# A change to a kernel

A Trainium2 kernel in Tile for eight cores. Each change is traced through the code before it is run; then its result is given, and at the end why.

## The inputs

From the reference program:

~~~python
D_MODEL = 1024
BATCH = 1
SEQ = 1024
DEPTH = 1
N_META = 16
EPS = 1e-6
MLA_HEADS = 8
Q_LORA_RANK = 384
KV_LORA_RANK = 256
QK_NOPE_DIM = 128
QK_ROPE_DIM = 64
V_HEAD_DIM = 128
MLA_WIDTH = MLA_HEADS * V_HEAD_DIM
ROPE_THETA = 10000.0
Q_BLOCK = 128
HGRN_KEY_DIM = 128
HGRN_HEADS = D_MODEL // HGRN_KEY_DIM
HGRN_VAL_DIM = D_MODEL // HGRN_HEADS
HGRN_K_WIDTH = HGRN_HEADS * HGRN_KEY_DIM
HGRN_V_WIDTH = HGRN_HEADS * HGRN_VAL_DIM
CHUNK = 64
SUB_CHUNK = 16
N_SUB = CHUNK // SUB_CHUNK
HGRN_PAD = CHUNK - N_META
D_FF = -(-8 * D_MODEL // (3 * 256)) * 256
IN_SIZES = [Q_LORA_RANK, KV_LORA_RANK, QK_ROPE_DIM,
            HGRN_K_WIDTH, HGRN_K_WIDTH, HGRN_K_WIDTH, HGRN_V_WIDTH, HGRN_V_WIDTH,
            D_MODEL, D_MODEL]
IN_WIDTH = int(sum(IN_SIZES))
IN_SPLIT = [int(v) for v in np.cumsum(IN_SIZES)[:-1]]
kernel_name = "hybrid_mla_hgrn2_gated_encoder"
_drawn_inputs = setup_float32
def setup_float32(seed: int = 0) -> dict:
    key = jax.random.key(0)
    ks = jax.random.split(key, 20)
    f32 = jnp.float32
    nrm = lambda k, shape, fan_in: jax.random.normal(k, shape, f32) * fan_in ** -0.5
    gain = lambda k, shape: 1.0 + 0.02 * jax.random.normal(k, shape, f32)
    return {
        "x": jax.random.normal(ks[0], (BATCH, SEQ, D_MODEL), f32),
        "meta_tokens": jax.random.normal(ks[1], (N_META, D_MODEL), f32),
        "g_mix_pre": gain(ks[2], (DEPTH, D_MODEL)),
        "w_in": nrm(ks[3], (DEPTH, D_MODEL, IN_WIDTH), D_MODEL),
        "g_cq": gain(ks[4], (DEPTH, Q_LORA_RANK)),
        "g_ckv": gain(ks[5], (DEPTH, KV_LORA_RANK)),
        "w_uq": nrm(ks[6], (DEPTH, Q_LORA_RANK, MLA_HEADS * (QK_NOPE_DIM + QK_ROPE_DIM)), Q_LORA_RANK),
        "w_ukv": nrm(ks[7], (DEPTH, KV_LORA_RANK, MLA_HEADS * (QK_NOPE_DIM + V_HEAD_DIM)), KV_LORA_RANK),
        "lb_logits": 0.1 * jax.random.normal(ks[8], (DEPTH + 1, 2, HGRN_K_WIDTH), f32),
        "g_hgrn": gain(ks[9], (DEPTH, HGRN_VAL_DIM)),
        "w_o": nrm(ks[10], (DEPTH, D_MODEL, D_MODEL), D_MODEL),
        "g_mix_post": gain(ks[11], (DEPTH, D_MODEL)),
        "g_ffn_pre": gain(ks[12], (DEPTH, D_MODEL)),
        "w_gate": nrm(ks[13], (DEPTH, D_MODEL, D_FF), D_MODEL),
        "w_up": nrm(ks[14], (DEPTH, D_MODEL, D_FF), D_MODEL),
        "w_down": nrm(ks[15], (DEPTH, D_FF, D_MODEL), D_FF),
        "g_ffn_post": gain(ks[16], (DEPTH, D_MODEL)),
    }
def setup_float32(seed=0):
    import zlib
    import numpy as np
    out = dict(_drawn_inputs(seed))
    spreads = {}
    factors = {'meta_tokens': 2.798,
     'g_cq': 8.0,
     'g_ckv': 8.0,
     'lb_logits': 22.475,
     'g_hgrn': 25.128,
     'g_mix_post': 3.428,
     'g_ffn_pre': 3.474,
     'g_ffn_post': 17.473}
    for name, (base, spread) in spreads.items():
        noise = np.random.default_rng([zlib.crc32(name.encode()), seed]).standard_normal(out[name].shape)
        drawn = base * np.exp(spread * noise) if base else spread * noise
        out[name] = __import__('jax').numpy.asarray(drawn.astype(out[name].dtype))
    for name, factor in factors.items():
        out[name] = (out[name] * factor).astype(out[name].dtype)
    return out
def setup_inputs():
    return {k: jnp.asarray(v).astype(jnp.bfloat16) for k, v in setup_float32(0).items()}
~~~

## The kernel

This version passes the check below. Parts that the changes do not touch are left out, as marked.

~~~python
import numpy as np
import concourse.bass as bass
from concourse import mybir
from concourse.kernels.custom_comms.mesh import (
    tile_mesh_allgather_device,
    tile_mesh_alltoall_device,
)
from concourse.libnrt import (
    PhysicalAddress,
    get_dma_mask_from_physical,
    logical_to_physical_core_id,
)
BF = mybir.dt.bfloat16
F32 = mybir.dt.float32
U8 = mybir.dt.uint8
HF = mybir.dt.float16
AF = mybir.ActivationFunctionType
OP = mybir.AluOpType
AX = mybir.AxisListType
GROUPS = [list(range(8))]
L, T, M = 1040, 1024, 16
D = 1024
DFF = 2816
EPS = 1e-6
NJ = 8
SCALE = 192.0 ** -0.5
ALL = ("core_a", "core_b", "hbm")
def input_shard_spec():
    return {"w_uq": (None, None, ALL), "w_ukv": (None, None, ALL), "lb_logits": (None, None, ALL)}
def _tables():
    inv = 10000.0 ** (-np.arange(0, 64, 2, dtype=np.float32) / 64)
    ang = np.arange(L, dtype=np.float32)[:, None] * inv[None, :].astype(np.float32)
    cos, sin = np.cos(ang).T, np.sin(ang).T
    return np.concatenate([cos, cos, -sin, sin], axis=0).astype(np.float32)
def _bytes(shape, dt):
    n = int(np.prod(shape[1:])) * {BF: 2, HF: 2, F32: 4, U8: 1}[dt]
    return (n + 31) // 32 * 32
class Region:
    def __init__(self, pool, base, limit, name):
        self.pool, self.off, self.end, self.name = pool, base, base + limit, name
    def __call__(self, name, shape, dt):
        n = _bytes(shape, dt)
        assert self.off + n <= self.end, (self.name, name, self.off + n - self.end)
        t = self.pool.tile(list(shape), dt, name=name, tag=name, offset=self.off)
        self.off += n
        return t
def kernel(tc, ins, outs):
    nc = tc.nc
    V, S, G, PE, SY = nc.vector, nc.scalar, nc.gpsimd, nc.tensor, nc.sync
    pid = nc.partition_id()
    x = ins["x"][0]
    w_in = ins["w_in"][0]
    out = outs[0]
    rope_t = nc.inline_tensor(_tables(), name="rope_tab")
    import ml_dtypes
    bf = ml_dtypes.bfloat16
    ident_d = nc.inline_tensor(np.eye(128, dtype=bf), name="ident_tab")
    fold = np.zeros((128, 128), dtype=bf)
    fold[np.arange(64), np.arange(64)] = 1
    fold[64 + np.arange(64), np.arange(64)] = 1
    fold_d = nc.inline_tensor(fold, name="fold_tab")
    sidx, tidx = np.arange(128)[:, None], np.arange(128)[None, :]
    same = (sidx // 32) == (tidx // 32)
    mf = np.tile((same & (sidx <= tidx)).astype(np.uint8), (1, 4))
    mb = np.tile((same & (sidx >= tidx)).astype(np.uint8), (1, 4))
    mask_d = nc.inline_tensor(np.concatenate([mf, mb], axis=1), name="mask_tab")
    with tc.sbuf_pool(name="ar", bufs=1) as pool, tc.psum_pool(name="ps", bufs=1) as psp:
        E0, E_N = 0, 63488
        H0, H_N = E0 + E_N, 53000 // 32 * 32
        R0, R_N = H0 + H_N, 45056
        C0 = R0 + R_N
        RE = Region(pool, E0, E_N, "E")
        RH = Region(pool, H0, H_N, "H")
        RR = Region(pool, R0, R_N, "R")
        RC = Region(pool, C0, 212800 - C0, "C")
        turn = {"big": 0, "sml": 0}
        def bank(name, shape, dt, b):
            return psp.tile(list(shape), dt, name=name, tag=name, offset=2048 * b)
        def big(name):
            turn["big"] += 1
            return bank(name, [128, 1024], F32, 2 * (turn["big"] % 3))
        def sml(name, shape, dt):
            turn["sml"] += 1
            return bank(name, shape, dt, 6 + turn["sml"] % 2)
        xt = [None] * NJ
        def load_x(eng, j, n):
            t = RE("x%d" % j, [128, n, 1024], BF)
            eng.dma_start(t[:], x[j * 128:(j + n) * 128, :].rearrange("(b p) d -> p b d", p=128))
            for i in range(n):
                xt[j + i] = t[:, i, :]
        ident = RC("ident", [128, 128], BF)
        vecs = RC("vecs", [12, 128], BF)
        mhalf = RC("mhalf", [128, 8], F32)
        V.memset(mhalf[:], -0.5)
        mtry = RC("mtry", [128, 1], F32)
        V.memset(mtry[:], 1.0)
        G.tensor_tensor(mtry[:], mtry[:], mhalf[:, 0:1], OP.pow)
        spn_off = RC.off
        spn = RC("spn", [128, 256], BF)
        V.memset(spn[:], 1.0)
        epsc = RC("epsc", [128, 1], F32)
        V.memset(epsc[:], EPS)
        sqw = RC("sqw", [128, 1], F32)
        phalf = RC("phalf", [128, 1], F32)
        V.memset(phalf[:], 0.5)
        meta_x = RE("meta_x", [128, 1024], BF)
        G.memset(meta_x[:], 0.0)
        load_x(SY, 0, 1)
        S.dma_start(ident[:], ident_d[:, :])
        S.dma_start(vecs[0:8, :], ins["g_mix_pre"][0].rearrange("(k p) -> k p", p=128))
        warm = RC("warm", [128, 1], F32)
        S.activation(warm[:], mhalf[:, 0:1], AF.Sigmoid)
        load_x(SY, 1, 1)
        SY.dma_start(vecs[8:12, :], ins["lb_logits"].rearrange("l d w -> (l d) w"))
        load_x(SY, 2, 2)
        load_x(SY, 4, 2)
        load_x(SY, 6, 2)
        SY.dma_start(meta_x[0:16, :], ins["meta_tokens"][:, :])
        hnT = RE("hnT", [128, 8, L], HF)
        wh = RE("wh", [128, 8, 7 * 128], BF)
        w7 = w_in[:, 704:704 + 7168].rearrange("(k p) (s c) -> p k s c", p=128, s=7)
        wc_off = RE.off - E0
        wc = RE("wc", [128, 8, 768], BF)
        def load_head(s):
            SY.dma_start(wh[:, :, s * 128:(s + 1) * 128], w7[:, :, s, bass.ds(pid * 128, 128)])
        for s in (1, 2, 0):
            load_head(s)
        SY.dma_start(wc[:, :, 0:704], w_in[:, 0:704].rearrange("(k p) c -> p k c", p=128))
        vec2 = RC("vec2", [13, 128], BF)
        SY.dma_start(vec2[0:3, :], ins["g_cq"][0].rearrange("(k p) -> k p", p=128))
        SY.dma_start(vec2[3:5, :], ins["g_ckv"][0].rearrange("(k p) -> k p", p=128))
        SY.dma_start(vec2[5:13, :], ins["g_ffn_pre"][0].rearrange("(k p) -> k p", p=128))
        rk = RR("rk", [128, 144], F32)
        SY.dma_start(rk[:, 0:128], rope_t[:, bass.ds(pid * 128 + M, 128)])
        SY.dma_start(rk[:, 128:144], rope_t[:, 0:16])
        foldT = RC("fold", [128, 128], BF)
        SY.dma_start(foldT[:], fold_d[:, :])
        for s in (3, 4, 5, 6):
            load_head(s)
        wuq = RR("wuq", [128, 3, 256], BF)
        SY.dma_start(wuq[:, :, 0:192], ins["w_uq"][0].rearrange("(k p) c -> p k c", p=128))
        wukv = RR("wukv", [128, 2, 256], BF)
        SY.dma_start(wukv[:], ins["w_ukv"][0].rearrange("(k p) c -> p k c", p=128))
        rq = RR("rq", [128, T], F32)
        SY.dma_start(rq[:], rope_t[:, M:L])
        masks = RC("masks", [128, 1024], U8)
        SY.dma_start(masks[:], mask_d[:, :])
        ghg = RC("ghg", [128, 128], BF)
        SY.dma_start(ghg[:], ins["g_hgrn"][0].partition_broadcast(128))
        wo_off = RC.off
        wo = RC("wo", [128, 8, 1024], BF)
        SY.dma_start(wo[:], ins["w_o"][0].rearrange("(k p) c -> p k c", p=128))
        hown = RC("hown", [128, 1024], BF)
        SY.dma_start(hown[:], x[bass.ds(pid * 128, 128), :])
        gpost = RC("gpost", [128, 1024], BF)
        SY.dma_start(gpost[:], ins["g_mix_post"][0].partition_broadcast(128))
        gpost2 = RC("gpost2", [128, 1024], BF)
        SY.dma_start(gpost2[:], ins["g_ffn_post"][0].partition_broadcast(128))
        wg = [None] * 8
        wgs = ins["w_gate"][0].rearrange("(k p) c -> p k c", p=128)
        def load_wg(k):
            wg[k] = pool.tile([128, DFF], BF, name="wg%d" % k, tag="wg%d" % k, offset=E0 + 2 * DFF * k)
            SY.dma_start(wg[k][:], wgs[:, k, :])
        ones = RC("ones", [128, 128], BF)
        G.memset(ones[:], 1.0)
        rst = RH("rst", [128, T], BF)
        G.memset(rst[:], 1.0)
        G.memset(rst[:].rearrange("p (n c) -> p n c", c=128)[:, :, 0:1], 0.0)
        gT_ps = sml("gT_ps", [128, 12], BF)
        gmix = RC("gmix", [128, 12], F32)
        nosync = mybir.DependencyInfo(mybir.DependencyClass.NoSync, mybir.DependencyReason.DATA)
        def after(b, a):
            tc.add_manual_dep(b.ins, a.ins.name, nosync, reason="order")
            return b
        def rstd(o, i, eps):
            p, n = o.shape[0], o.shape[1]
            V.tensor_scalar(o, i, eps, None, OP.add)
            G.tensor_tensor(o, o, mhalf[0:p, 0:n], OP.pow)
        junk = RH("junk", [128, 1024], BF)
        junkv = pool.tile([128, 1024], BF, name="junkv", tag="junkv", offset=RH.off + 8256)
        ssx = RC("ssx", [128, 9], F32)
        rsx = RC("rsx", [128, 9], F32)
        gmb = gmix[:, 0:8].unsqueeze(2)
        identh = RC("identh", [128, 128], HF)
        V.tensor_copy(identh[:], ident[:])
        dg_off = RC.off
        dg_ = [RC("dg%d" % i, [128, 128], HF) for i in range(3)]
        tiles = [(xt[j], 128, M + 128 * j) for j in range(8)] + [(meta_x[:], 16, 0)]
        tps = {}
        def nsq(idx, eng):
            src = tiles[idx][0]
            if eng is S:
                S.activation(junk[:], src, AF.Square, accum_out=ssx[:, idx:idx + 1])
            else:
                V.scalar_tensor_tensor(junkv[:], src, 1.0, src, OP.mult, OP.mult, accum_out=ssx[:, idx:idx + 1])
            G.tensor_scalar(rsx[:, idx:idx + 1], ssx[:, idx:idx + 1], D * EPS, None, OP.add)
            rs_last[0] = G.tensor_tensor(rsx[:, idx:idx + 1], rsx[:, idx:idx + 1], mhalf[:, 0:1], OP.pow)
        rs_last = [None]
        dum0 = bank("dum0", [128, 512], F32, 6)
        def spin(n):
            for _ in range(n):
                PE.matmul(dum0[:, 0:256], ident[:], spn[:], start=True, stop=True)
        def ntr(idx):
            src, np_, col = tiles[idx]
            dg = dg_[idx % 3]
            V.tensor_scalar(dg[:, 0:np_], identh[:, 0:np_], rsx[:, idx:idx + 1], 32.0, OP.mult, OP.mult)
            turn["big"] += 1
            b = 2 * (turn["big"] % 3)
            tp = [bank("tp%d_%d" % (idx, i), [128, 4, 128], F32, b + i) for i in range(2)]
            for k in range(8):
                PE.matmul(tp[k // 4][:, k % 4, 0:np_], src[:, k * 128:(k + 1) * 128], dg[:, 0:np_], start=True, stop=True)
            tps[idx] = tp
        def nev(idx, ks=7):
            src, np_, col = tiles[idx]
            tp = tps[idx]
            for k in range(ks, 8):
                S.activation(hnT[:, k, col:col + np_], tp[1][:, k - 4, 0:np_], AF.Copy, scale=gmix[:, k:k + 1])
            for i in range(2):
                n = 4 if i == 0 else ks - 4
                V.tensor_tensor(hnT[:, 4 * i:4 * i + n, col:col + np_], tp[i][:, 0:n, 0:np_],
                                gmb[:, 4 * i:4 * i + n, :].broadcast_to([128, n, np_]), OP.mult)
        lbd = RC("lbd", [128, 4], F32)
        lb = RC("lb", [128, 4], F32)
        noml = RC("noml", [128, 2], F32)
        def lb_ops():
            V.tensor_tensor(lbd[:, 0:2], gmix[:, 8:10], gmix[:, 10:12], OP.subtract)
            V.tensor_tensor(lbd[:, 2:4], gmix[:, 10:12], gmix[:, 8:10], OP.subtract)
            S.activation(lb[:], lbd[:], AF.Sigmoid)
        def proj_m():
            pm = big("pm")[:, 0:16]
            for k in range(8):
                PE.matmul(pm, wh[:, k, 128:256], hnT[:, k, 0:M], start=(k == 0), stop=(k == 7))
            return lambda: S.activation(sg[0][:, 0:M], pm, AF.Sigmoid)
        sg_off = [RH.off, RH.off + 4160]
        sg = [RH("sg0", [128, L], F32), RH("sg1", [128, T], F32)]
        b_ = [RH("b0", [128, T], F32), RH("b1", [128, T], F32)]
        bm = RH("bm", [128, 16], F32)
        et_ = [RH("et%d" % i, [128, T], BF) for i in range(3)]
        def late(nm):
            o, shp = {"kq1": (wc_off, [128, T]), "th": (wc_off + 2048, [128, 8, 384]), "g1": (wc_off + 8192, [128, 8, 128])}[nm]
            return pool.tile(shp, BF, name="l_" + nm, tag="l_" + nm, offset=E0 + o)
        kk0_off = RR.off
        kk_ = [RR("k0", [128, L], BF), RR("k1", [128, T], BF)]
        qT = RR("qT", [128, T], BF)
        def proj_f(d, h):
            ps = sml("pf%d%d" % (d, h), [128, 512], F32)
            o = (M if d == 0 else 0) + h * 512
            def part(c):
                t0 = M + h * 512 + c * 256
                for k in range(8):
                    PE.matmul(ps[:, c * 256:(c + 1) * 256], wh[:, k, (1 + d) * 128:(2 + d) * 128], hnT[:, k, t0:t0 + 256],
                              start=(k == 0), stop=(k == 7))
            return part, lambda: S.activation(sg[d][:, o:o + 512], ps[:], AF.Sigmoid)
        ET = mybir.EngineType
        with tc.manual_schedule(engines={ET.PE, ET.Activation, ET.DVE, ET.Pool}):
            nsq(0, S)
            nsq(1, V)
            nsq(2, S)
            spin(10)
            PE.transpose(gT_ps[:], vecs[:, :], ident[0:12, 0:12])
            ntr(0)
            V.tensor_copy(gmix[:], gT_ps[:])
            nsq(3, S)
            ntr(1)
            spin(3)
            nev(0, 8)
            ntr(2)
            spin(3)
            nev(1)
            nsq(4, S)
            ntr(3)
            f00, a00 = proj_f(0, 0)
            f00(0)
            nev(2)
            nsq(5, S)
            ntr(4)
            f10, a10 = proj_f(1, 0)
            f10(0)
            nev(3)
            nsq(6, S)
            ntr(5)
            f00(1)
            nev(4)
            nsq(7, S)
            ntr(6)
            nev(5)
            nsq(8, S)
            a00()
            f10(1)
            ntr(7)
            nev(6, 6)
            a10()
            f01, a01 = proj_f(0, 1)
            f01(0)
            ntr(8)
            nev(7, 6)
            nev(8, 8)
            f11, a11 = proj_f(1, 1)
            f11(0)
            f01(1)
            lb_ops()
            a01()
            proj_m()()
            f11(1)
            sig_last = a11()
            V.tensor_scalar(noml[:], lb[:, 2:4], -1.0, None, OP.mult)
            pow_last = rs_last[0]
        for k in range(3):
            load_wg(k)
        for d in range(2):
            V.tensor_scalar(kk_[d][:], sg[d][:], noml[:, d:d + 1], lb[:, 2 + d:3 + d], OP.mult, OP.add)
        for d in range(2):
            ln_last = after(S.activation(sg[d][:], sg[d][:], AF.Ln, scale=lb[:, 2 + d:3 + d], bias=lb[:, d:d + 1]), sig_last)
        after(G.tensor_copy(wc[:, :, 704:736], wc[:, :, 672:704]), pow_last)
        after(G.tensor_copy(wc[:, :, 736:768], wc[:, :, 640:672]), pow_last)
        after(G.tensor_copy(wuq[:, :, 192:224], wuq[:, :, 160:192]), pow_last)
        after(G.tensor_copy(wuq[:, :, 224:256], wuq[:, :, 128:160]), pow_last)
        g2_ps = sml("g2_ps", [128, 14], BF)
        PE.transpose(g2_ps[:, 0:13], vec2[:, :], ident[0:13, 0:13])
        gc = RC("gc", [128, 5], F32)
        V.tensor_scalar(gc[:, 0:3], g2_ps[:, 0:3], float(384.0 ** 0.5), None, OP.mult)
        V.tensor_scalar(gc[:, 3:5], g2_ps[:, 3:5], 16.0, None, OP.mult)
        gffT = RC("gffT", [128, 8], F32)
        V.tensor_copy(gffT[:], g2_ps[:, 5:13])
        hT = RR("hT", [128, 8, 144], HF)
        V.tensor_copy(hT[:, :, 0:128], hnT[:, :, bass.ds(pid * 128 + M, 128)])
        V.tensor_copy(hT[:, :, 128:144], hnT[:, :, 0:M])
        pc = big("pc")
        pcs = [pc[:, 0:144], pc[:, 144:288], pc[:, 288:432], pc[:, 512:656], pc[:, 656:800], pc[:, 800:944]]
        for c in range(6):
            for k in range(8):
                PE.matmul(pcs[c], wc[:, k, c * 128:(c + 1) * 128], hT[:, k, :], start=(k == 0), stop=(k == 7))
        sqc = RR("sqc", [128, 5, 144], BF)
        S.activation(sqc[:, 0:3, :], pc[:, 0:432].rearrange("p (c t) -> p c t", c=3), AF.Square)
        S.activation(sqc[:, 3:5, :], pc[:, 512:800].rearrange("p (c t) -> p c t", c=2), AF.Square)
        ssc = sml("ssc", [128, 2, 144], F32)
        for c in range(3):
            PE.matmul(ssc[:, 0, :], ones[:], sqc[:, c, :], start=(c == 0), stop=(c == 2))
        for c in range(2):
            PE.matmul(ssc[:, 1, :], ones[:], sqc[:, 3 + c, :], start=(c == 0), stop=(c == 1))
        rsc = RR("rsc", [128, 2, 144], F32)
        lnc = RR("lnc", [128, 2, 144], F32)
        epc = RC("epc", [128, 2], F32)
        G.memset(epc[:, 0:1], 384 * EPS)
        G.memset(epc[:, 1:2], 256 * EPS)
        for i in range(2):
            ln_last = S.activation(lnc[:, i, :], ssc[:, i, :], AF.Ln, bias=epc[:, i:i + 1])
        for i in range(2):
            exp0 = after(S.activation(rsc[:, i, :], lnc[:, i, :], AF.Exp, scale=-0.5), ln_last)
        mine = RR("mine", [128, 6, 128], HF)
        cmz = RC("cmz", [128, 2, 128], HF)
        G.memset(cmz[:], 0.0)
        krT = RC("krT", [128, L], HF)
        for c in range(5):
            r = rsc[:, 0 if c < 3 else 1, :]
            V.scalar_tensor_tensor(mine[:, c, :], pcs[c][:, 0:128], gc[:, c:c + 1], r[:, 0:128], OP.mult, OP.mult)
            if c >= 3:
                V.scalar_tensor_tensor(cmz[:, c - 3, 0:16], pcs[c][:, 128:144], gc[:, c:c + 1], r[:, 128:144], OP.mult, OP.mult)
        rkp = RR("rkp", [128, 144], HF)
        V.tensor_tensor(rkp[:], pcs[5], rk[:], OP.mult)
        pkr = sml("pkr", [128, 144], F32)
        PE.matmul(pkr[:], foldT[:], rkp[:], start=True, stop=True)
        V.tensor_copy(mine[:, 5, :], pkr[:, 0:128])
        V.tensor_copy(krT[:, 0:16], pkr[:, 128:144])
        every = RR("every", [128, 8, 768], HF)
        tile_mesh_allgather_device(tc, every[:], mine[:].rearrange("p c t -> p (c t)"), "R p f -> S p R f", replica_groups=GROUPS)
        pq = big("pq")
        sq_ = late("kq1")
        for h in range(2):
            sl = slice(h * 512, (h + 1) * 512)
            for k in range(8):
                PE.matmul(pq[:, sl], wh[:, k, 0:128], hnT[:, k, M + h * 512:M + (h + 1) * 512], start=(k == 0), stop=(k == 7))
            after(S.activation(sq_[:, sl], pq[:, sl], AF.Tanh, scale=0.5), exp0)
            V.scalar_tensor_tensor(qT[:, sl], sq_[:, sl], 1.0, pq[:, sl], OP.add, OP.mult)
        vT = RR("vT", [128, 8, 128], BF)
        vm = RC("vm", [128, 128], BF)
        th = late("th")
        Gt = RC("Gt", [128, 8, 128], BF)
        tga = RC("tga", [128, 8, 128], BF)
        pvm = sml("pvm", [128, 128], F32)
        for k in range(8):
            PE.matmul(pvm[:], hnT[:, k, 0:128], wh[:, k, 384:512], start=(k == 0), stop=(k == 7))
        V.tensor_copy(vm[:], pvm[:])
        g1 = late("g1")
        def gates(jp):
            ps = big("pg%d" % jp)
            for jj in range(2):
                j = 2 * jp + jj
                p5 = ps[:, jj * 512:(jj + 1) * 512]
                for k in range(8):
                    PE.matmul(p5, hnT[:, k, M + 128 * j:M + 128 * (j + 1)], wh[:, k, 384:896],
                              start=(k == 0), stop=(k == 7))
            p3 = ps[:].rearrange("p (j c) -> p j c", j=2)
            sl = slice(2 * jp, 2 * jp + 2)
            S.activation(vT[:, sl, :], p3[:, :, 0:128], AF.Copy)
            after(S.activation(th[:, sl, :], p3[:, :, 128:512], AF.Tanh, scale=0.5), exp0)
            V.scalar_tensor_tensor(g1[:, sl, :], th[:, sl, 0:128], 1.0, p3[:, :, 128:256], OP.add, OP.mult)
        rst1 = rst[:, :]
        V.tensor_tensor_scan(b_[0][:], rst1, sg[0][:, M:L], 0.0, OP.mult, OP.add)
        V.tensor_tensor_scan(b_[1][:, ::-1], rst1, sg[1][:, ::-1], 0.0, OP.mult, OP.add)
        V.tensor_tensor_scan(bm[:], ones[:, 0:16], sg[0][:, 0:M], 0.0, OP.mult, OP.add)
        dm = RH("dm", [128, 16], F32)
        V.tensor_scalar(dm[:], bm[:], -1.0, bm[:, 15:16], OP.mult, OP.add)
        em = RH("em", [128, 16], BF)
        after(S.activation(em[:], dm[:], AF.Exp), exp0)
        ksm = RC("ksm", [128, 128], BF)
        G.memset(ksm[:], 0.0)
        V.tensor_tensor(ksm[:, 0:M], em[:], kk_[0][:, 0:M], OP.mult)
        dt_ = [pool.tile([128, T], F32, name="dt%d" % i, tag="dt%d" % i, offset=sg_off[i]) for i in range(2)]
        cnt = [0, 0]
        def dtmp():
            cnt[0] += 1
            return dt_[cnt[0] % 2]
        def etmp():
            cnt[1] += 1
            return et_[cnt[1] % 3]
        def v4(t):
            return t[:].rearrange("p (n b c) -> p n b c", b=4, c=32)
        def v3(t):
            return t[:].rearrange("p (m c) -> p m c", c=32)
        Asb, kstT, qI, Sbf = [], [], [], []
        Abuf = [[RH("A%d%d" % (d, h), [128, 4, 128], BF) for h in range(2)] for d in range(2)]
        ktbuf = [RH("kstT%d" % d, [128, 8, 128], BF) for d in range(2)]
        qibuf = [RH("qI%d" % d, [128, T], BF) for d in range(2)]
        shoff = {}
        def SH(nm, d):
            if nm not in shoff:
                shoff[nm] = RH.off
                RH.off += 2048
                assert RH.off <= RH.end
            return pool.tile([128, T], BF, name="%s%d" % (nm, d), tag="%s%d" % (nm, d), offset=shoff[nm])
        dec = []
        kT_i = []
        def hgrn_dir(d):
            b, k, q = b_[d], kk_[d], qT
            ko = M if d == 0 else 0
            kv = k[:, ko:ko + T]
            mid = 15 if d == 0 else 16
            end = 31 if d == 0 else 0
            order = [0, 1, 2, 3] if d == 0 else [3, 2, 1, 0]
            dr = dtmp()
            V.tensor_tensor(v3(dr), v3(b), v3(b)[:, :, mid:mid + 1].broadcast_to([128, 32, 32]), OP.subtract)
            e1, e2 = etmp(), etmp()
            after(S.activation(e1[:], dr[:], AF.Exp), exp0)
            after(S.activation(e2[:], dr[:], AF.Exp, scale=-1.0), exp0)
            qd = SH("qd", d)
            kd = SH("kd", d)
            V.tensor_tensor(qd[:], e1[:], q[:], OP.mult)
            V.tensor_tensor(kd[:], e2[:], kv, OP.mult)
            dp = dtmp()
            if d == 0:
                V.tensor_tensor(v4(dp)[:, :, 1:4, :], v4(b)[:, :, 1:4, :], v4(b)[:, :, 0:3, 31:32].broadcast_to([128, 8, 3, 32]), OP.subtract)
                V.tensor_copy(v4(dp)[:, :, 0, :], v4(b)[:, :, 0, :])
            else:
                V.tensor_tensor(v4(dp)[:, :, 0:3, :], v4(b)[:, :, 0:3, :], v4(b)[:, :, 1:4, 0:1].broadcast_to([128, 8, 3, 32]), OP.subtract)
                V.tensor_copy(v4(dp)[:, :, 3, :], v4(b)[:, :, 3, :])
            eP = etmp()
            after(S.activation(eP[:], dp[:], AF.Exp), exp0)
            Db = RH("Db%d" % d, [128, 8, 4], F32)
            after(S.activation(Db[:], v4(dp)[:, :, :, end], AF.Exp), exp0)
            qP = SH("qP", d)
            V.tensor_tensor(qP[:], eP[:], q[:], OP.mult)
            ds_ = dtmp()
            G.tensor_tensor(v3(ds_), v3(b)[:, :, end:end + 1].broadcast_to([128, 32, 32]), v3(b), OP.subtract)
            if d == 0:
                eS = etmp()
            else:
                eS = pool.tile([128, T], BF, name="eS1", tag="eS1", offset=kk0_off)
            eS_i = after(S.activation(eS[:], ds_[:], AF.Exp), exp0)
            if d == 1 and kT_i:
                after(kT_i[0], eS_i)
            ks = SH("ks", d)
            V.tensor_tensor(ks[:], eS[:], kv, OP.mult)
            r0, r1, r2, r3 = order
            Nm = RH("Nm%d" % d, [128, 8, 4], F32)
            Mm = RH("Mm%d" % d, [128, 8, 4], F32)
            Km = RH("Km%d" % d, [128, 8, 4], F32)
            G.memset(Nm[:], 1.0)
            G.memset(Mm[:], 1.0)
            G.memset(Km[:], 1.0)
            G.tensor_copy(Nm[:, :, r1], Db[:, :, r0])
            G.tensor_tensor(Nm[:, :, r2], Db[:, :, r0], Db[:, :, r1], OP.mult)
            G.tensor_tensor(Nm[:, :, r3], Nm[:, :, r2], Db[:, :, r2], OP.mult)
            dc = RH("dec%d" % d, [128, 8], F32)
            G.tensor_tensor(dc[:], Nm[:, :, r3], Db[:, :, r3], OP.mult)
            dec.append(dc)
            G.tensor_copy(Mm[:, :, r2], Db[:, :, r3])
            G.tensor_tensor(Mm[:, :, r1], Db[:, :, r3], Db[:, :, r2], OP.mult)
            G.tensor_tensor(Mm[:, :, r0], Mm[:, :, r1], Db[:, :, r1], OP.mult)
            G.tensor_copy(Km[:, :, r0], Db[:, :, r1])
            G.tensor_copy(Km[:, :, r3], Db[:, :, r2])
            def mulb(eng, o, i, m):
                return eng.tensor_tensor(v4(o), v4(i), m[:, :, :].unsqueeze(3).broadcast_to([128, 8, 4, 32]), OP.mult)
            kst = SH("kst", d)
            kst_i = mulb(G, kst, ks, Mm)
            qi = qibuf[d]
            after(mulb(G, qi, qP, Nm), kst_i)
# ... lines 498 to 503 left out
            A = Abuf[d]
# ... lines 505 to 527 left out
            def mm_b(half):
                pd = sml("pd%d%d" % (d, half), [128, 4, 128], F32)
                for n4 in range(4):
                    n = half * 4 + n4
                    c = slice(n * 128, (n + 1) * 128)
                    PE.matmul(pd[:, n4, :], kd[:, c], qd[:, c], start=True, stop=True)
                V.copy_predicated(A[half][:], masks[:, d * 512:(d + 1) * 512].rearrange("p (n c) -> p n c", n=4), pd[:])
            def kT():
                kt = ktbuf[d]
                tp = sml("ktp%d" % d, [128, 8, 128], BF)
                for n in range(8):
                    PE.transpose(tp[:, n, :], kst[:, n * 128:(n + 1) * 128], ident[:])
                kT_i.append(S.copy(kt[:], tp[:]))
                kstT.append(kt)
# ... lines 542 to 557 left out
        St[0] += [pool.tile([128, 128], F32, name="St%d" % (2 + i), tag="St%d" % (2 + i), offset=o) for i, o in enumerate((spn_off, dg_off))]
        PA, PB, PC = (2 * ((turn["big"] + i) % 3) for i in (1, 2, 3))
# ... lines 560 to 574 left out
        def proj(name, w, k0, nk, b):
            ps = bank(name, [128, 1024], F32, b)
            for h in range(2):
                for k in range(nk):
                    mv = every[:, 4 * h:4 * h + 4, (k0 + k) * 128:(k0 + k + 1) * 128]
                    PE.matmul(ps[:, h * 512:(h + 1) * 512], w[k], mv, start=(k == 0), stop=(k == nk - 1))
            return ps
        def step(d, i):
            a = St[d]
            src = (lambda n: pu0[:, n, :]) if d == 0 else (lambda n: pu1[:, n, :])
            if i == 0:
                V.tensor_copy(a[0][:], src(7))
                m = len(a)
            else:
                n = i - 1 if d == 0 else 7 - i
                m = len(a)
                V.scalar_tensor_tensor(a[i % m][:], a[(i - 1) % m][:], dec[d][:, n:n + 1], src(n), OP.mult, OP.add)
            G.tensor_copy(Sbf[d][:, i if d == 0 else 6 - i, :], a[i % m][:])
# ... lines 593 to 656 left out
        AT = Region(pool, E0 + 45056, E_N - 45056, "AT")
# ... lines 658 to 670 left out
        def recip(j):
            V.reciprocal(rsm[:, j:j + 1], poms[j][:, 128:129])
# ... lines 673 to 680 left out
            def rowmax():
                V.tensor_reduce(mx[:, j:j + 1], ps[:], AX.X, OP.max)
                if j >= 3:
                    recip(j - 3)
                V.tensor_scalar(nb[:, j:j + 1], mx[:, j:j + 1], mxm[:, j:j + 1], -SCALE, OP.max, OP.mult)
            return None, rowmax
        def scores(j):
            scores_parts(j)[1]()
        def exps(j):
            P = Pb[j % 3]
            S.activation(P[:, 0:T], sps[j][:], AF.Exp, scale=SCALE, bias=nb[:, j:j + 1])
            S.activation(P[:, T:L], sm_[:, j, :], AF.Exp, scale=SCALE, bias=nb[:, j:j + 1])
        def transp(j):
            P = Pb[j % 3]
            tq = bank("tq%d" % j, [128, 8, 128], BF, PA + j % 2)
            pom = bank("pom%d" % j, [128, 512], F32, 6 + j % 2 if j < 7 else PC)
            mt = pom[:, 256:512].bitcast(BF).rearrange("p (n c) -> p n c", n=4)
            for n in range(9):
                PE.transpose(tq[:, n, :] if n < 5 else mt[:, n - 5, :], P[:, n * 128:(n + 1) * 128], ident[:])
            tqs[j], poms[j] = (tq, mt), pom
        def evac(j):
            tq, mt = tqs[j]
            PT = pool.tile([128, 9, 128], BF, name="PT%d" % j, tag="PT%d" % j, offset=Tb[j % 3])
            S.copy(PT[:, 0:5, :], tq[:, 0:5, :])
            V.tensor_copy(PT[:, 5:9, :], mt)
            PTs[j] = PT
        def pv_mm(j):
            po = poms[j][:, 0:130]
            for n in range(9):
                PE.matmul(po, PTs[j][:, n, :], vv[:, n, :], start=(n == 0), stop=(n == 8))
        def pv_v(j):
            if j in (5, 6):
                recip(j)
            ma = pool.tile([128, 128], BF, name="ma%d" % j, tag="ma%d" % j, offset=mab + 256 * j)
            V.scalar_tensor_tensor(ma[:], poms[j][:, 0:128], rsm[:, j:j + 1], tga[:, j, :], OP.mult, OP.mult)
            mas[j] = ma
        def mix(j):
            (V if j >= 5 else G).tensor_tensor(mas[j][:], mas[j][:], rr[:, j, :], OP.add)
        pos = {}
        def hgrn_out(g):
            po_ = bank("po_%d" % g, [128, 4, 128], F32, 6 + g)
            for m in range(4):
                n = 4 * g + m
                c = slice(n * 128, (n + 1) * 128)
                o = po_[:, m, :]
                PE.matmul(o, Asb[0][g][:, m, :], vT[:, n, :], start=True, stop=False)
                PE.matmul(o, Asb[1][g][:, m, :], vT[:, n, :], start=False, stop=False)
                if n < 7:
                    PE.matmul(o, qI[1][:, c], Sbf[1][:, n, :], start=False, stop=False)
                PE.matmul(o, qI[0][:, c], Sbf[0][:, n, :], start=False, stop=True)
            pos[g] = po_
        def hgrn_sq(g):
            S.activation(osq[:, 4 * g:4 * g + 4, :], pos[g][:], AF.Square)
        def hgrn_cp(g):
            S.copy(osb[:, 4 * g:4 * g + 4, :], pos[g][:])
        def hgrn_sum(g):
            V.tensor_reduce(sso[:, 4 * g:4 * g + 4], osq[:, 4 * g:4 * g + 4, :], AX.X, OP.add)
        def hgrn_norm():
            G.tensor_scalar(rso[:], sso[:], 4 * 128 * EPS, None, OP.add)
            G.tensor_tensor(rso[:], rso[:], mhalf[:], OP.pow)
            G.tensor_tensor(rr[:], osb[:], Gt[:], OP.mult)
            G.tensor_tensor(rr[:], rr[:], rso[:].unsqueeze(2).broadcast_to([128, 8, 128]), OP.mult)
# ... lines 743 to 783 left out
            def warm_up(n, rhs):
                for _ in range(n):
                    PE.matmul(dum[:], ident[:], rhs, start=True, stop=True)
# ... lines 787 to 806 left out
        wu = pool.tile([128, 8, DFF], BF, name="wu", tag="wu", offset=H0)
        wd = pool.tile([128, 22, 1024], BF, name="wd", tag="wd", offset=R0)
        wus = ins["w_up"][0].rearrange("(k p) c -> p k c", p=128)
        wds = ins["w_down"][0].rearrange("(k p) c -> p k c", p=128)
        fch = [(i * 512, min(512, DFF - i * 512)) for i in range(6)]
        for k in range(3, 8):
            load_wg(k)
        for k in range(0, 8, 2):
            SY.dma_start(wu[:, k:k + 2, :], wus[:, k:k + 2, :])
        G.tensor_copy(wd[:, 0:22, 0:1], mixR[:, 0, 0:22].unsqueeze(2))
        for k in range(0, 22, 4):
            e = min(22, k + 4)
            SY.dma_start(wd[:, k:e, :], wds[:, k:e, :])
        H2 = Region(pool, E0 + 45056, E_N - 45056, "H2")
        def j2(i):
            return pool.tile([128, 1024], BF, name="j2_%d" % i, tag="j2_%d" % i, offset=h2t_end)
        h2t_end = H2.off + 4096 + 2048 + 2048
        py = [bank("py%d" % h, [128, 512], F32, 2 + h)[:, 0:w] for h, w in enumerate((512, 384, 128))]
# ... lines 825 to 827 left out
        HC = [slice(0, 512), slice(512, 896), slice(896, 1024)]
        def stats(ps, o, jk, h):
            S.activation(jk[:, HC[h]], ps[h], AF.Square, scale=1.0 / 32, accum_out=st[:, o + 1 + h:o + 2 + h])
            if h == 0:
                G.tensor_scalar(st[:, o + 1:o + 2], st[:, o + 1:o + 2], EPS, None, OP.add)
            elif h == 1:
                G.tensor_tensor(st[:, o + 1:o + 2], st[:, o + 1:o + 2], st[:, o + 2:o + 3], OP.add)
            else:
                S.activation(st[:, o:o + 1], st[:, o + 3:o + 4], AF.Sqrt, bias=st[:, o + 1:o + 2])
        jk0 = j2(0)
        dum2 = bank("dum2", [128, 512], F32, 1)
        def warm_up2(n):
            for _ in range(n):
                PE.matmul(dum2[:], ident[:], wo[:, 0, 0:512], start=True, stop=True)
# ... lines 842 to 850 left out
        def chunk0(k):
            for u in range(2):
                w = (wg[k][:, 0:512], wu[:, k, 0:512])[u]
                PE.matmul(pgus[0][u][:], h2T[k // 2][:, k % 2, :], w, start=(k == 0), stop=(k == 7))
        def gate_up(i, k, u, b):
            f = fch[i][0] + b * 128
            w = (wg[k][:, f:f + 128], wu[:, k, f:f + 128])[u]
            PE.matmul(pgus[i][u][:, b, :], w, h2n[k // 2][:, k % 2, :], start=(k == 0), stop=(k == 7))
# ... lines 859 to 880 left out
        HX = Region(pool, H0 + 45056, H_N - 45056, "HX")
# ... lines 882 to 896 left out
        for i, (f0, fn) in enumerate(fch):
# ... lines 898 to 905 left out
            if i == 0:
                sl = pool.tile([128, 512], BF, name="sil0", tag="sil0", offset=H2.off)
# ... lines 908 to 912 left out
            else:
                sl = pool.tile([128, 4, 128], BF, name="sil%d" % i, tag="sil%d" % i, offset=H2.off + 1024 * (i % 2))
# ... lines 915 to 923 left out
        jk2 = pool.tile([128, 1024], BF, name="jk2", tag="jk2", offset=E0 + 6144)
        t2 = pool.tile([128, 1024], F32, name="t2", tag="t2", offset=E0 + 2048)
# ... lines 926 to 931 left out
        NP = 4
        W = 1024 // NP
        ob = [pool.tile([128, W], BF, name="ob%d" % h, tag="ob%d" % h, offset=E0 + 8192 + 2 * W * h) for h in range(NP)]
        oall = [pool.tile([128, 8, W], BF, name="oall%d" % h, tag="oall%d" % h, offset=wo_off + 16 * W * h) for h in range(NP)]
# ... lines 936 to 938 left out
        man.__exit__(None, None, None)
        print("SBUF left", {r.name: r.end - r.off for r in (RE, RH, RR, RC, H2)})
        with tc.collective(replica_groups=GROUPS, shared_outs=[o[:] for o in oall], sems=NP) as cc:
            for arm in tc.SwitchCoreId([mybir.EngineType.Pool], n=128):
# ... lines 943 to 955 left out
        with tc.If(pid == 0):
            o4 = out[0].rearrange("(r p) (h f) -> p r h f", p=128, h=NP)
            for h in range(NP):
                S.dma_start(o4[:, 0, h, :], ob[h][:])
                SY.dma_start(o4[:, 1:8, h, :], oall[h][:, 1:8, :])
~~~

## The check

Each version is built for the chip and then run in the instruction-level simulator with its race detector on. The run must end, and the outputs must be finite and agree with the reference within bounds. A version can fail by a data race, a semaphore race, a deadlock, NaN or inf, wrong values, a read of memory that it has not written, or a refusal by the build. The simulator fills memory that was never written with NaN and refuses most reads of bytes that still belong to an earlier tile. Tile gives a tile its slot at its first write; tiles of one tag take their slots in the order in which the code first writes them, while other ready work may be reordered; a deadlock over slots is found when the kernel is built.

## Change 1, to the kernel above

~~~diff
--- before.py
+++ after.py
@@ -114,8 +114,8 @@
         SY.dma_start(vecs[8:12, :], ins["lb_logits"].rearrange("l d w -> (l d) w"))
         load_x(SY, 2, 2)
         load_x(SY, 4, 2)
-        load_x(SY, 6, 2)
-        SY.dma_start(meta_x[0:16, :], ins["meta_tokens"][:, :])
+        x6 = RE("x6", [128, 2, 1024], BF)
+        xt[6], xt[7] = x6[:, 0, :], x6[:, 1, :]
         hnT = RE("hnT", [128, 8, L], HF)
         wh = RE("wh", [128, 8, 7 * 128], BF)
         w7 = w_in[:, 704:704 + 7168].rearrange("(k p) (s c) -> p k s c", p=128, s=7)
@@ -123,7 +123,10 @@
         wc = RE("wc", [128, 8, 768], BF)
         def load_head(s):
             SY.dma_start(wh[:, :, s * 128:(s + 1) * 128], w7[:, :, s, bass.ds(pid * 128, 128)])
-        for s in (1, 2, 0):
+        load_head(1)
+        SY.dma_start(x6[:], x[768:1024, :].rearrange("(b p) d -> p b d", p=128))
+        SY.dma_start(meta_x[0:16, :], ins["meta_tokens"][:, :])
+        for s in (2, 0):
             load_head(s)
         SY.dma_start(wc[:, :, 0:704], w_in[:, 0:704].rearrange("(k p) c -> p k c", p=128))
         vec2 = RC("vec2", [13, 128], BF)
@@ -274,8 +277,6 @@
             nev(2)
             nsq(5, S)
             ntr(4)
-            f10, a10 = proj_f(1, 0)
-            f10(0)
             nev(3)
             nsq(6, S)
             ntr(5)
@@ -283,17 +284,19 @@
             nev(4)
             nsq(7, S)
             ntr(6)
+            f10, a10 = proj_f(1, 0)
+            f10(0)
             nev(5)
             nsq(8, S)
             a00()
+            ntr(7)
             f10(1)
-            ntr(7)
             nev(6, 6)
-            a10()
             f01, a01 = proj_f(0, 1)
             f01(0)
             ntr(8)
             nev(7, 6)
+            a10()
             nev(8, 8)
             f11, a11 = proj_f(1, 1)
             f11(0)
~~~

### Trace

1. The hunks, in order.
 - Hunk 1: `load_x(SY, 6, 2)` becomes an allocation of `x6` ([128, 2, 1024] BF, region E) with `xt[6]` and `xt[7]` bound by hand. The `meta_x` DMA leaves this spot.
 - Hunk 2: the SP queue order becomes head 1, `x6`, meta, head 2, head 0.
 - Hunk 3: `proj_f(1, 0)` and `f10(0)` leave the place after `ntr(4)`.
 - Hunk 4: they reappear after `ntr(6)`. `f10(1)` goes behind `ntr(7)`, and `a10()` goes behind `nev(7, 6)`. This touches tile `pf10`, `sg[1]` columns 0:512, and the `sml` turn.

2. Does `x6` keep its address and bytes? `load_x` named its tile "x%d" % 6 with the same shape, between `x4` and `hnT`. Region E offsets: `meta_x` 0, `x0` 2048, `x1` 4096, `x2` 6144, `x4` 10240, `x6` 14336 to 18432. Nothing after it shifts, including `wc_off`. The source `x[768:1024, :]` is j=6, n=2 of the old slice with the same rearrange, and the two views are the old `t[:, i, :]`.

3. Who writes `x6` and `meta_x` before the first read? `nsq(6, S)` and `nsq(7, S)` read the halves, and `ntr(6)` and `ntr(7)` read them on PE. The new DMA line precedes all of these in program order, so each read depends on it. `G.memset(meta_x[:], 0.0)` still precedes the 16-row DMA, and `nsq(8, S)` comes after it. The tile list takes `xt[j]` after both bindings. The DMA engine gives no completion order on a queue, as the Trainium skill states on DMA; Tile's dependency semaphores provide the order instead.

4. Can the SP reorder make a cycle? `load_head(1)` writes `wh`, whose bytes no earlier tile holds, so it waits for no compute. Neither does `x6`. Of compute, the meta DMA waits only for the early Pool memset. Head 2 follows, and only `f10` and `f11` read it (columns 256:384 of `wh`). Nothing ahead of head 2 on SP depends on `f10`, so no loop forms.

5. Which PSUM banks do the `sml` tiles get? `gT_ps` is turn 1, bank 7. `pf00` is turn 2, bank 6. `pf10` is turn 3, bank 7. `pf01` is turn 4, bank 6. `pf11` is turn 5, bank 7. The creation sequence f00, f10, f01, f11 survives the move, so every number stands. `proj_f` never advances `big`.

6. Is each bank free at its new first write? `pf10` needs `V.tensor_copy(gmix[:], gT_ps[:])`, far earlier. `pf01` in bank 6 needs `a00()`, issued before `ntr(7)`, and `f01(0)` comes after it. `pf11` in bank 7 needs `a10()`, now issued after `nev(7, 6)` but still before `nev(8, 8)` and `f11(0)`. Had `a10` landed behind `f11(0)`, PE would wait on a later instruction; it does not.

7. Are the `hnT` columns ready? `f10(0)` reads tokens 16..271 (tiles 0 and 1), after `nev(0, 8)` and `nev(1)`. `f10(1)` reads 272..527 (tiles 2 and 3), after `nev(2)` and `nev(3)`. `f01(0)` reads tiles 4 and 5, after `nev(5)`. `f01(1)` and `f11(1)` still follow `nev(7, 6)`.

8. Accumulation in bank 7: `f10(0)` closes at k=7 before `f10(1)` sends its start, which clears bits but not data over the bank, per the Trainium skill on PSUM. Columns 0:256 get no further addition, so they keep their values. `ntr(7)` between the parts is big turn 8, bank 4 and 5, apart from bank 7.

9. Do the manual engine queues still run to the end?
 - PE: `ntr(6)`, `f10(0)`, `ntr(7)`, `f10(1)`, `f01(0)`, `ntr(8)`.
 - ACT: `nsq(7)`, `nev(5)`, `nsq(8)`, `a00`, `nev(6)`, `nev(7)`, `a10`.
 - DVE: `nev(5)`, dg for 7, `nev(6)`, dg for 8, `nev(7)`.

 `ntr(7)` reuses `dg_[1]` and the banks of `ntr(4)`, whose `nev(4)` came earlier. `ntr(8)` takes bank 0 after `nev(5)`. `a10` needs `f10(1)`, earlier on PE. Every edge points backwards in program order, so no cycle closes.

10. Does late `a10` disturb anything after it? It writes `sg[1]` 0:512; `a11` writes 512:1024 and is still `sig_last`. The `kk_[1]` and Ln reads come after the block and depend on both halves. Names `f10` and `a10` are bound before each call.

11. Weighing: the riskiest access is `f11(0)` writing bank 7 behind the delayed `a10()`, and the line order `a10()` then `nev(8, 8)` then `proj_f(1, 1)` closes it. The left-out lines are untouched by the diff. The forecast is that the version passes with the same arithmetic.

Verdict before the run: it passes the check (chance of passing: 95 in 100).

### Result

The version passed the check.

## Why change 1 passed

A near version deadlocked:

~~~text
concourse.bass_interp.DeadlockException: Deadlock detected!
Tile pf00_292 (needed by I-293, InstMatmult from kernel.py::252) is waiting for a slot of tag 'pf00' (without tag= or offset=, a tile's tag is its name) of pool 'ps' (bufs=1); live tiles on the bytes of that tag's free slots: dum0_193.
Tile wg0_470 (needed by I-471, InstDMACopy from kernel.py::164) is waiting for a slot of tag 'wg0' (without tag= or offset=, a tile's tag is its name) of pool 'ar' (bufs=1); live tiles on the bytes of that tag's free slots: meta_x_121.
[cut]
~~~

From that version to this one:

~~~diff
--- before.py
+++ after.py
@@ -115,4 +115,6 @@
         load_x(SY, 2, 2)
         load_x(SY, 4, 2)
+        x6 = RE("x6", [128, 2, 1024], BF)
+        xt[6], xt[7] = x6[:, 0, :], x6[:, 1, :]
         hnT = RE("hnT", [128, 8, L], HF)
         wh = RE("wh", [128, 8, 7 * 128], BF)
@@ -123,5 +125,5 @@
             SY.dma_start(wh[:, :, s * 128:(s + 1) * 128], w7[:, :, s, bass.ds(pid * 128, 128)])
         load_head(1)
-        load_x(SY, 6, 2)
+        SY.dma_start(x6[:], x[768:1024, :].rearrange("(b p) d -> p b d", p=128))
         SY.dma_start(meta_x[0:16, :], ins["meta_tokens"][:, :])
         for s in (2, 0):
@@ -276,5 +278,4 @@
             nsq(5, S)
             ntr(4)
-            spin(2)
             nev(3)
             nsq(6, S)
~~~

The place where this version could most easily have broken is bank 6. `dum0 = bank("dum0", [128, 512], F32, 6)` lies there, and `pf00`, the second `sml` tile, takes bank 6 too. Tile can give `pf00` its slot only when every access to `dum0` is done.

In the passing version the last spin of `dum0` is the `spin(3)` after `ntr(2)`, ahead of `f00(0)` in the manual PE order. The wait therefore points backwards.

The near version has a `spin(2)` after `ntr(4)`, behind `f00(0)`. Its matmuls still write `dum0`, so the tile stays live. PE is held in written order at the first `pf00` matmul and cannot reach the spin that would end `dum0`. The message names this pair: `pf00_292` waiting, `dum0_193` live. Removing `spin(2)` breaks the cycle.

The `wg0` line is likely a consequence: `wg0` starts at `E0`, on the bytes of `meta_x`, whose reads in `ntr(8)` come later on the stalled PE.

The rule that a slot waits for all accesses of the tile it replaces comes from the message and the stated release behaviour of Tile; the manual order comes from the code.

On a chip. No chip run of this version is shown, and a pass in the simulator leaves that open.

The trace in hindsight. Step 6 decided the slots it listed, and recounting confirms them: banks 7, 6, 7, 6, 7 in step 5, and big turn 8 on banks 4 and 5 in step 8. It left out one neighbour: `pf00` also follows `dum0` in bank 6, which is the pair the near version deadlocked on. Step 9's "no cycle closes" holds here, though that release edge was never listed; it too points backwards, from `f00(0)` to the `spin(3)` after `ntr(2)`. The result settles the doubts in steps 4 and 9 about a cycle at build time. No step rested on left-out lines.

To carry over. When work is moved or filler is left inside a manual schedule, list every tile on the same PSUM bank, warm-up tiles included, and check that the last access of the earlier tile stands before the first write of the later one.
